# A change to a kernel

A Trainium2 kernel in raw Bass. Each change is traced through the code before it is run; then its result is given, and at the end why.

## The inputs

From the reference program:

~~~python
D_MODEL = 1024
BATCH = 1
SEQ = 256
DEPTH = 2
HEAD_DIM = 64
RWKV_DIM = 3 * D_MODEL // 8
CONV_DIM = D_MODEL // 4
ATTN_DIM = D_MODEL - RWKV_DIM - CONV_DIM
RWKV_HEADS = RWKV_DIM // HEAD_DIM
CONV_GROUPS = CONV_DIM // HEAD_DIM
ATTN_HEADS = ATTN_DIM // HEAD_DIM
DECAY_LORA = 32
ICLR_LORA = 32
VRES_LORA = 16
GATE_LORA = 64
RWKV_IN = 3 * RWKV_DIM + DECAY_LORA + ICLR_LORA + GATE_LORA
CONV_IN = 3 * CONV_DIM
ATTN_IN = 3 * ATTN_DIM
N_IN = RWKV_IN + CONV_IN + ATTN_IN
CONV_WIDTH = 3
DILATED_PATTERNS = ((128, 1), (512, 4), (2048, 16))
ATTN_BLOCK = 128
DIL_SPAN = ATTN_BLOCK * 16
ROPE_THETA = 10000.0
D_FF = 3584
N_EXPERTS = 8
TOP_K = 2
MOE_BLOCK = 128
N_DENSE = (DEPTH + 1) // 2
N_MOE = DEPTH // 2
NORM_EPS = 1e-6
GN_EPS = 64e-5
kernel_name = 'hybrid_rwkv7_shortconv_dilatedattn_moe'
~~~

The reference program's inputs, by name, type and shape:

~~~text
x: float32 [1, 256, 1024]
mix_norm: float32 [2, 1024]
w_in: float32 [2, 1024, 3200]
tshift_mu: float32 [2, 1280]
vres_w_in: float32 [1, 1024, 16]
vres_mu: float32 [1, 16]
vres_v0: float32 [1, 384]
vres_v2: float32 [1, 16, 384]
decay_w0: float32 [2, 384]
decay_w2: float32 [2, 32, 384]
iclr_a0: float32 [2, 384]
iclr_a2: float32 [2, 32, 384]
gate_g2: float32 [2, 64, 384]
k_k: float32 [2, 384]
k_a: float32 [2, 384]
r_k: float32 [2, 6, 64]
ln_x_w: float32 [2, 384]
ln_x_b: float32 [2, 384]
conv_w: float32 [2, 3, 256]
conv_out_norm: float32 [2, 4, 64]
q_norm: float32 [2, 64]
k_norm: float32 [2, 64]
attn_out_norm: float32 [2, 6, 64]
w_o: float32 [2, 1024, 1024]
ffn_norm: float32 [2, 1024]
dense_wg: float32 [1, 1024, 3584]
dense_wu: float32 [1, 1024, 3584]
dense_wd: float32 [1, 3584, 1024]
router: float32 [1, 1024, 8]
moe_wg: float32 [1, 8, 1024, 3584]
moe_wu: float32 [1, 8, 1024, 3584]
moe_wd: float32 [1, 8, 3584, 1024]
~~~

## The kernel

This version passes the check below. Parts that the changes do not touch are left out, as marked.

~~~python
from contextlib import ExitStack
import numpy as np
import concourse.bass as bass
from concourse import mybir
F32 = mybir.dt.float32
F32R = mybir.dt.float32r
I32 = mybir.dt.int32
U32 = mybir.dt.uint32
U8 = mybir.dt.uint8
ALU = mybir.AluOpType
ACT = mybir.ActivationFunctionType
AX = mybir.AxisListType
P = 128
D = 1024
T = 256
L = 2
KT = D // P
RW = 384
NRT = RW // P
# ... lines 20 to 23 left out
NE = 8
C = 64
NC = T // C
CW = 512
NJ = F // CW
HALF = KT * CW // 2
SLOTS = 6
FIRST_OVER = 4
PIECE = HALF // 2
PIECES = 4
# ... lines 34 to 55 left out
        at, n = CONST_COLS[name]
# ... lines 57 to 77 left out
    seen = np.zeros((T, T))
# ... lines 79 to 100 left out
def decoder_trunk(nc, x, consts, masks, params, lora, vres_v2, w_in, vres_w, w_o, dense_wg, dense_wu, dense_wd,
                  router, gains, moe_wg, moe_wu, moe_wd, h_rows, out):
    with ExitStack() as ctx:
        def sem(name):
            return ctx.enter_context(nc.semaphore(name))
        ring = ctx.enter_context(nc.sbuf_tensor("ring", [P, SLOTS, HALF], F32))
# ... lines 107 to 111 left out
        flag = ctx.enter_context(nc.sbuf_tensor("flag", [P, 1], I32))
# ... lines 113 to 117 left out
        w_hi = ctx.enter_context(nc.sbuf_tensor("w_hi", [P, PIECES, PIECE], F32R))
        w_lo = ctx.enter_context(nc.sbuf_tensor("w_lo", [P, PIECES, PIECE], F32R))
        acts_hi = ctx.enter_context(nc.sbuf_tensor("acts_hi", [P, KT * T], F32R))
        acts_lo = ctx.enter_context(nc.sbuf_tensor("acts_lo", [P, KT * T], F32R))
        da_hi = ctx.enter_context(nc.sbuf_tensor("da_hi", [P, 4 * T], F32R))
        da_lo = ctx.enter_context(nc.sbuf_tensor("da_lo", [P, 4 * T], F32R))
        psum = ctx.enter_context(nc.psum_tensor("bank", [P, 8, 512], F32))
        bank = [psum[:, b, :] for b in range(8)]
        h_hi, h_lo = (a[:, :].rearrange("p (k t) -> p k t", k=KT) for a in (acts_hi, acts_lo))
# ... lines 127 to 151 left out
        pT = keep.take(22 * T).rearrange("p (k t) -> p k t", k=22)
# ... lines 153 to 159 left out
        g_gate = keep.take(NRT * T).rearrange("p (i t) -> p i t", i=NRT)
        bonus = keep.take(NRT * T).rearrange("p (i t) -> p i t", i=NRT)
# ... lines 162 to 189 left out
        u_tok, y_cross, y_tok = lv, lt, p1
# ... lines 191 to 214 left out
        def const(name, rows=P):
            at, n = CONST_COLS[name]
            return cst[0:rows, at:at + n]
        def param(l, name, i=0):
            at = l * N_PARAM + PARAM_COLS[name][0] + i
            return prm[:, at:at + 1]
        def spread(ap, n):
            return ap.rearrange("p (a m) -> p a m", a=1).to_broadcast([ap.shape[0], n, ap.shape[1]])
        def stretch(ap, n):
            return ap.rearrange("p (m a) -> p m a", a=1).to_broadcast([ap.shape[0], ap.shape[1], n])
# ... lines 225 to 243 left out
        ident = const("ident")
# ... lines 245 to 253 left out
        ring_in = [sem(f"ring_in{s}") for s in range(SLOTS)]
        hi_ready = sem("hi_ready")
        lo_ready = sem("lo_ready")
        pc_free = sem("pc_free")
# ... lines 258 to 269 left out
        conv_root = sem("conv_root")
# ... lines 271 to 276 stand in the diff
        h_ready = sem("h_ready")
# ... lines 278 to 328 left out
        gn_root = sem("gn_root")
# ... lines 330 to 335 stand in the diff
        ex_done = sem("ex_done")
# ... lines 337 to 343 left out
        att_out = sem("att_out")
        wo_done = sem("wo_done")
        wo_added = sem("wo_added")
# ... lines 347 to 360 left out
        flag_ready = sem("flag_ready")
# ... lines 362 to 393 left out
        CHUNKS = (4, 5, 6, 2, 0, 1, 3)
# ... lines 395 to 408 left out
        SPLIT_IN = (4, 5, 2, 0, 1)
        TOGETHER = (4, 5, 2, 0)
        UNIT_BANKS = {4: (0, 0, 1, 1), 5: (2, 2, 3, 3), 6: (0, 1, 0), 2: (2, 2, 3, 3), 0: (0, 0, 1, 1), 1: (2, 3, 0, 1),
# ... lines 412 to 420 stand in the diff
        def bank_place(l, u):
# ... lines 422 to 436 left out
        stream = []
        for l in range(L):
            us = units(l)
            for place, ch in enumerate(CHUNKS):
                if ch in SPLIT_IN:
                    stream += [("in", l, ch, hf, (lo_ready, IN0[l, ch] + 2 * hf + 2)) for hf in range(2)]
# ... lines 443 to 450 stand in the diff
        slot_of, count_of, before = [], [], []
        filled, user, at_slot = [0] * SLOTS, [None] * SLOTS, FIRST_OVER
        for n, item in enumerate(stream):
            if item[0] == "o" and stream[n - 1][0] == "in":
# ... lines 455 to 461 left out
        halves = {item[:4]: n for n, item in enumerate(stream)}
# ... lines 463 to 471 left out
        def half_cols(slot):
            return ring[:, slot, :].rearrange("p (k c) -> p k c", k=KT // 2)
        def half_rows(slot):
            return ring[:, slot, :].rearrange("p (i c) -> p i c", i=2)
        SUM_BANKS = (7, 5, 3, 5)
        WO_BANKS = (0, 1, 6, 7)
        TURN_AT = 2
        ROWS_BANKS = ((2, 3), (4, 0))
# ... lines 480 to 487 stand in the diff
            sp.dma_start(cst[:, 0:2 * P], consts[:, 0:2 * P]).then_inc(ident_in, 16)
# ... lines 489 to 502 stand in the diff
                if before[n] is not None:
                    sp.wait_ge(*stream[before[n]][4])
                    if stream[before[n]][0] == "in" and kind != "in" and slot >= FIRST_OVER:
                        mixers_done(l)
                w = {"in": w_in[l], "o": w_o[l], "g": dense_wg[0], "u": dense_wu[0], "d": dense_wd[0]}[kind]
                fetch(kind, slot, w, j, hf).then_inc(ring_in[slot], 16)
                if n == 1:
                    sp.dma_start(cst[:, 2 * P:N_CONST], consts[:, 2 * P:N_CONST]).then_inc(consts_in, 16)
                if n == 3:
                    sp.dma_start(mask_in, masks).then_inc(inputs_in, 16)
                    sp.dma_start(lora_w, lora.rearrange("l p n -> p l n")).then_inc(inputs_in, 16)
                    sp.dma_start(v2w[0:16, :], vres_v2).then_inc(inputs_in, 16)
                    sp.dma_start(vres_wt, vres_w.rearrange("(k p) n -> p k n", p=P)).then_inc(inputs_in, 16)
                    sp.dma_start(router_w, router.rearrange("(k p) n -> p k n", p=P)).then_inc(inputs_in, 16)
            def load_expert(e, i):
                kind, j, hf = EXPERT[i]
                w = {"g": moe_wg, "u": moe_wu, "d": moe_wd}[kind]
                fetch(kind, e_slot[i], w[e], j, hf).then_inc(ring_in[e_slot[i]], 16)
# ... lines 521 to 550 left out
            def then(ins):
                pool_steps[0] += 1
                ins.then_inc(pool_step, 1)
                pool.wait_ge(pool_step, pool_steps[0])
# ... lines 555 to 623 left out
        def _(pe):
# ... lines 625 to 640 left out
            def three(out_, a_hi, a_lo, b_hi, b_lo, first, final, **kw):
                pe.matmul(out_, a_hi, b_hi, start=first, stop=False, **kw)
                pe.matmul(out_, a_hi, b_lo, start=False, stop=False, **kw)
                return pe.matmul(out_, a_lo, b_hi, start=False, stop=final, **kw)
# ... lines 645 to 653 left out
            def sum_squares(n, k, frees=0):
                pe.wait_ge(sq_ready, KT * (n - 1) + k + 1)
                for b in range(2):
                    last = pe.matmul(bank[SUM_BANKS[n]][:, b:b + 1], hT[:, k, b * P:(b + 1) * P], ones[:, 0:1],
                                     start=k == b == 0, stop=k == KT - 1, skip_group_check=True)
                    if frees and b == 0:
                        last.then_inc(pc_free, frees)
                if k == KT - 1:
                    last.then_inc(ss_ready, 1)
            def spread_rms(n):
                pe.wait_ge(ms_ready, n + 1)
                for b in range(2):
                    last = mm(bank[SUM_BANKS[n]][:, T + b * P:T + (b + 1) * P], rms[:, b:b + 1].to_broadcast([P, P]), ident)
                last.then_inc(rn_ready, 1)
            conv_sq = [pT[:, 14, :], pT[:, 15, :]]
# ... lines 669 to 682 stand in the diff
                ns = [halves[("in", l, ch, hf)] for hf in range(2)]
                if first and ch in SPLIT_IN:
                    pe.wait_ge(lo_ready, IN0[l, ch] + 4)
                elif first:
                    for m in ns:
                        pe.wait_ge(ring_in[slot_of[m]], count_of[m])
                b, _, seen = bank_place(l, u)
                if seen:
                    pe.wait_ge(unit_kept, UNIT0[l] + seen)
                b = bank[b]
                for k in range(KT):
                    w = half_cols(slot_of[ns[k // 4]])[:, k % 4, :]
                    if ch in SPLIT_IN:
                        ws = slice(k % 2 * CW + n % 4 * P, k % 2 * CW + (n % 4 + 1) * P)
# ... lines 697 to 706 left out
            def project_together(l, ch, mine, us0, hooks):
                for q in range(PIECES):
                    pe.wait_ge(lo_ready, IN0[l, ch] + q + 1)
                    if q == 0:
                        seen = max(bank_place(l, us0 + i)[2] for i in range(len(mine)))
                        if seen:
                            pe.wait_ge(unit_kept, UNIT0[l] + seen)
                    for i in range(2):
# ... lines 715 to 728 left out
                        for m, (kind, n) in enumerate(mine):
                            b, at, _ = bank_place(l, us0 + m)
                            o = bank[b][:, at:at + T]
                            first, final = k == 0 and m % 2 == 0, k == KT - 1
                            if kind == "cm":
                                ws = slice(i * CW + n % 4 * P, i * CW + (n % 4 + 1) * P)
                                last = three(o, w_hi[:, q, ws], w_lo[:, q, ws], h_hi[:, k, :], h_lo[:, k, :],
                                             first, final, skip_group_check=True)
                            else:
                                ws, hs = slice(i * CW + 2 * P, i * CW + 4 * P), slice(n * P, (n + 1) * P)
                                last = three(o, h_hi[:, k, hs], h_lo[:, k, hs], w_hi[:, q, ws], w_lo[:, q, ws],
                                             first, final, skip_group_check=True)
                    last.then_inc(pc_free, 1)
                    if q in hooks:
                        hooks[q]()
            def lora_product(kind, l, banks):
                for i in range(NRT):
                    o = bank[banks[i // 2]][:, i % 2 * T:i % 2 * T + T]
                    cols = slice(i * P, (i + 1) * P)
                    if kind == "v":
                        last = mm(o, v2w[0:16, cols], pv[0:16, :])
                    else:
# ... lines 751 to 766 stand in the diff
                    last = pe.transpose(bank[b][:, i * P:(i + 1) * P], src[:, i, u * P:(u + 1) * P], ident)
                last.then_inc(tok_done, 1)
            def recurrence(l):
                kT, vT, rT = pT[:, 3:6, :], pT[:, 6:9, :], pT[:, 0:3, :]
# ... lines 771 to 887 left out
                def outputs(chunks, lhs, rhs, first):
                    for h in range(HEADS):
                        for c in chunks:
                            q = c % 2 * C
                            last = pe.matmul(bank[(5, 2)[c // 2]][q:q + C, h * HD:(h + 1) * HD], block_of(lhs, h, c),
                                             token_block(rhs, h, c), start=first and h == 0, stop=not first,
                                             skip_group_check=True)
# ... lines 895 to 929 left out
                spread_conv(l)
# ... lines 931 to 953 stand in the diff
                for t in range(2):
# ... lines 955 to 1017 left out
            for l in range(L):
# ... lines 1019 to 1041 left out
                for u, unit in enumerate(us):
                    ch = CHUNKS[unit[0]]
# ... lines 1044 to 1059 left out
                    if at == ("cm", 14):
                        pe.wait_ge(bonus_in, l + 1)
                        for i in range(NRT):
# ... lines 1063 to 1073 stand in the diff
                        sum_squares(1, 2 * j - 2)
# ... lines 1075 to 1078 left out
                else:
# ... lines 1080 to 1085 left out
                    def columns(kind, j):
                        if j:
                            pe.wait_ge(ds_done if kind == "g" else da_ready, j)
                        for q in range(4):
                            pe.wait_ge(lo_ready, DENSE0 + 4 * place_of[(kind, j)] + q + 1)
                            for i in range(2):
                                k = 2 * q + i
                                if kind == "g" and j == k == 0:
                                    pe.wait_ge(h_high, KT + 1)
                                    for low in range(2):
                                        if low:
                                            pe.wait_ge(h_low, KT + 1)
                                        for t in range(4):
                                            ws = slice(t * P, (t + 1) * P)
# ... lines 1100 to 1104 left out
                                for t in range(4):
                                    ws = slice(i * CW + t * P, i * CW + (t + 1) * P)
# ... lines 1107 to 1110 left out
                    def down_piece(j, q, dts):
                        for dt in dts:
                            ws = slice(dt * P, (dt + 1) * P)
# ... lines 1114 to 1259 left out
            pe.wait_ge(flag_ready, 1)
# ... lines 1261 to 1264 left out
        def _(act):
            steps = [0]
            def then(ins):
                steps[0] += 1
                ins.then_inc(act_step, 1)
                act.wait_ge(act_step, steps[0])
            def copy(o, i, **kw):
                return act.activation(o, i, ACT.Copy, **kw)
            def high_h(n, ks=range(KT)):
                for k in ks:
                    act.wait_ge(h_ready, KT * n + k + 1)
                    copy(h_hi[:, k, :], hT[:, k, :]).then_inc(h_high, 1)
            def split_in(l, ch, pieces=range(4)):
                for q in pieces:
                    n = halves[("in", l, ch, q // 2)]
                    if q % 2 == 0:
# ... lines 1281 to 1286 stand in the diff
                    act.activation(hT[:, 4 * hf + 2 * b:4 * hf + 2 * b + 2, :].rearrange("p k t -> p (k t)"), bank[ROWS_BANKS[hf][b]][:, :], ACT.Square,
                                   accum_out=row_sums[:, 2 * hf + b:2 * hf + b + 1]).then_inc(row_squared, 1)
                for b in range(2):
                    copy(x_tok[:, b, 512 * hf:512 * (hf + 1)], bank[ROWS_BANKS[hf][b]][:, :]).then_inc(act_turned, 1)
            def norm(n, ready, between=None):
# ... lines 1292 to 1307 stand in the diff
                scratch = hT.rearrange("p (b k) t -> p b (k t)", b=2)
# ... lines 1309 to 1353 left out
            def recurrence(l):
# ... lines 1355 to 1392 left out
                copy(p1[:, RW:2 * RW], bank[5][:, 0:RW]).then_inc(p1_kept, 1)
# ... lines 1394 to 1411 left out
                act.wait_ge(bonus_ready, l + 1)
# ... lines 1413 to 1424 stand in the diff
                    last = act.activation(o_sq[:, b, h, :], o_tok[:, b, h, :], ACT.Square,
# ... lines 1426 to 1436 left out
            def keep_probs(l, h):
                act.wait_ge(tp_done, HEADS * l + h + 1)
                copy(probs_t, bank[3][:, 0:3 * P]).then_inc(tp_kept, 1)
            def dense_split(kind, j, pieces=range(4)):
                for q in pieces:
                    n = halves[(kind, 0, j, q // 2)]
                    if q % 2 == 0:
                        act.wait_ge(ring_in[slot_of[n]], count_of[n])
                    act.wait_ge(pc_free, DENSE0 + 4 * place_of[(kind, j)] + q + 1)
                    copy(w_hi[:, q, :], ring[:, slot_of[n], q % 2 * PIECE:(q % 2 + 1) * PIECE]).then_inc(
                        hi_ready, 1)
            def split(kind, j, at1, pieces=range(4)):
                for q in pieces:
                    c = 4 * place_of[(kind, j)] + q
                    h = c // 2
                    if q % 2 == 0:
                        act.wait_ge(ring_in[e_slot[h]], at1 * (16 * FILLS) + e_count[h])
                    act.wait_ge(pc_free, at1 * PIECES_E + (MOE0 + c + 1))
                    raw = ring[:, e_slot[h], c % 2 * PIECE:(c % 2 + 1) * PIECE]
                    copy(w_hi[:, q, :], raw).then_inc(hi_ready, 1)
            for l in range(L):
# ... lines 1458 to 1498 left out
                for kind, n in [("cm", n) for n in (4, 5, 6, 7, 12, 13, 14, 15)]:
                    keep_unit(l, kind, n)
                    if (kind, n) == ("cm", 5):
                        act.wait_ge(cs_ready, l + 1)
                        then(act.activation(inv_w.rearrange("p i (c t) -> p i c t", c=NC), w65[:, :, :, 1:C + 1],
                                            ACT.Exp, scale=DECAY))
# ... lines 1505 to 1525 stand in the diff
                        if j:
# ... lines 1527 to 1530 left out
                    def dense_high(j):
                        act.wait_ge(da_ready, j + 1)
                        if j:
                            last_user = ("d", j - 1) if j < NJ - 1 else ("u", j)
                            act.wait_ge(pc_free, PIECES + DENSE0 + 4 * (place_of[last_user] + 1))
                        copy(da_parts(j)[0], dense_act).then_inc(da_high, 1)
# ... lines 1537 to 1605 left out
            act.wait_ge(flag_ready, 1)
# ... lines 1607 to 1610 left out
        def _(dve):
            steps = [0]
            def then(ins):
                steps[0] += 1
                ins.then_inc(dve_step, 1)
                dve.wait_ge(dve_step, steps[0])
            TT = dve.tensor_tensor
            TS = dve.tensor_scalar
            STT = dve.scalar_tensor_tensor
            def split_in(l, ch, pieces=range(4)):
                for q in pieces:
                    n = halves[("in", l, ch, q // 2)]
# ... lines 1623 to 1632 stand in the diff
                dve.wait_ge(rn_ready, n + 1)
                for k in range(KT):
# ... lines 1635 to 1642 stand in the diff
                def keep_x(i):
                    dve.wait_ge(x_turned, i + 1)
                    TS(xT[:, 2 * i:2 * i + 2, :].rearrange("p k t -> p (k t)"), bank[TURN_BANKS[i]][:, :], 1.0, None,
# ... lines 1646 to 1674 left out
            def head_factor(n, b, first, second, ops):
                dve.wait_ge(hs_sum, n + 1)
                then(TS(head_rn[0:SEL_ROWS, :], bank[b][0:SEL_ROWS, 0:T], first, second, *ops))
                dve.reciprocal(head_rn[0:SEL_ROWS, :], head_rn[0:SEL_ROWS, :]).then_inc(hs_rec, 1)
            def recurrence(l):
                def copied(ap, mask, b):
                    return dve.copy_predicated(by_six(ap), spread(mask, 6), by_six(bank[b][:, 0:QUAD]))
# ... lines 1682 to 1687 stand in the diff
                    masked(0, e, "strict", 4 + e)
# ... lines 1689 to 1692 left out
                dve.wait_ge(gram_done, 6 * l + 5)
# ... lines 1694 to 1699 stand in the diff
                        keep_output(l, lev - 2)
# ... lines 1701 to 1725 left out
                def add_u(c):
# ... lines 1727 to 1731 left out
                    TT(by_parity(u_tok), psum[q:q + C, 6:8, 0:NRT * HD].rearrange("p e (i d) -> p e i d", i=NRT),
                       by_parity(p1), ALU.add).then_inc(u_ready, 1)
                def scale_conv(i):
                    dve.wait_ge(conv_spread, l + 1)
                    return STT(pT[:, 10 + i, :], pT[:, 12 + i, :], param(l, "conv_g", i),
                               bank[3][:, i * T:(i + 1) * T], ALU.mult, ALU.mult)
# ... lines 1738 to 1743 left out
                keep_output(l, 5)
# ... lines 1745 to 1754 stand in the diff
                dve.wait_ge(y_done, l + 1)
# ... lines 1756 to 1761 left out
                then(dve.tensor_reduce(mean, y3, AX.X, ALU.add))
                then(TS(mean, mean, 1.0 / HD, None, ALU.mult))
                then(TT(y3, y3, stretch(mean, HD), ALU.subtract))
# ... lines 1765 to 1781 stand in the diff
                nmax = small[:, 80 + 2 * (a % 2):82 + 2 * (a % 2)]
# ... lines 1783 to 1785 left out
                if h == HEADS - 1:
                    TS(conv_rms, bank[2][:, 3 * P:3 * P + 8], 1.0 / HD, NORM_EPS, ALU.mult, ALU.add).then_inc(conv_kept, 1)
                STT(pr, bank[2][:, 0:3 * P], HD ** -0.5, const("bias"), ALU.mult, ALU.add).then_inc(sc_read, 1)
# ... lines 1789 to 1791 left out
                TS(nmax, nmax, -1.0, None, ALU.mult).then_inc(mx_ready, 1)
# ... lines 1793 to 1805 left out
            def dense_split(kind, j, pieces=range(4)):
                for q in pieces:
                    n = halves[(kind, 0, j, q // 2)]
                    dve.wait_ge(hi_ready, DENSE0 + 4 * place_of[(kind, j)] + q + 1)
                    TT(w_lo[:, q, :], ring[:, slot_of[n], q % 2 * PIECE:(q % 2 + 1) * PIECE],
                       w_hi[:, q, :].bitcast(F32), ALU.subtract).then_inc(lo_ready, 1)
            def split(kind, j, at1, pieces=range(4)):
                for q in pieces:
                    c = 4 * place_of[(kind, j)] + q
                    dve.wait_ge(hi_ready, at1 * PIECES_E + (MOE0 + c + 1))
                    raw = ring[:, e_slot[c // 2], c % 2 * PIECE:(c % 2 + 1) * PIECE]
                    TT(w_lo[:, q, :], raw, w_hi[:, q, :].bitcast(F32), ALU.subtract).then_inc(lo_ready, 1)
            dve.memset(spare[:, 0:T], 0.0).then_inc(warm_set, 1)
            dve.memset(gn_eps, GN_EPS)
            dve.memset(eps, NORM_EPS).then_inc(eps_set, 1)
# ... lines 1821 to 1827 stand in the diff
                if l:
                    gain0 = N_PARAM * l + PARAM_COLS["ffn_norm"][0]
                    TT(router_w, router_w, stretch(prm[:, gain0:gain0 + KT], NE), ALU.mult).then_inc(router_set, 1)
                split_in(l, 5)
# ... lines 1832 to 1846 left out
                shift(l, pT[:, 9:10, :], lambda i: param(l, "mu", 9), tmp1, lora_in).then_inc(lora_ready, 1)
# ... lines 1848 to 1899 left out
                else:
                    dve.wait_ge(lora_kept, LORA0[l] + 4)
                    then(TT(tmp1, v_first, vT, ALU.subtract))
                    then(TT(tmp1, tmp1, bonus, ALU.mult))
                    then(TT(vT, vT, tmp1, ALU.add))
                dve.wait_ge(hs_bc, 2 * l + 2)
                TT(kk[:, 0:2, :], kk[:, 0:2, :], bank[5][:, :].rearrange("p (i t) -> p i t", i=2), ALU.mult)
# ... lines 1907 to 1912 stand in the diff
                for i in range(NRT):
                    STT(aT[:, i, :].rearrange("p (c t) -> p c t", c=NC),
                        kk[:, i, :].rearrange("p (c t) -> p c t", c=NC), -1.0, w65[:, i, :, 0:C],
# ... lines 1916 to 1935 stand in the diff
                        if j:
                            dve.wait_ge(da_low, j)
                        for i in range(2):
                            cs = slice(i * 512, (i + 1) * 512)
                            last = TT(dense_act[:, cs], dense_sil[:, cs], bank[2 + i][:, :], ALU.mult)
                        last.then_inc(da_ready, 1)
                    def dense_low(j):
                        dve.wait_ge(da_ready, j + 1)
                        dve.wait_ge(da_high, j + 1)
                        TT(da_parts(j)[1], dense_act, da_parts(j)[0].bitcast(F32), ALU.subtract).then_inc(da_low, 1)
# ... lines 1946 to 1965 left out
            def per(ap):
                return ap.rearrange("p (b e) -> p b e", b=2)
            sel, logits, first, second, cand, gates = (cols(16 * n) for n in range(6))
            top1, top2, at_, g1, g2 = (cols(128 + 2 * n, 2) for n in range(5))
            rank, cmax, rank_first = cols(144), cols(162, 1), cols(164, 2)
# ... lines 1971 to 1983 left out
            TT(sel, first, second, ALU.add).then_inc(route_sel, 1)
            dve.wait_ge(row_squared, 4)
            TT(rms, row_sums[:, 0:2], row_sums[:, 2:4], ALU.add).then_inc(ss_ready, 1)
# ... lines 1987 to 1999 left out
            then(STT(rank_first, per(bank[6][:, 0:16])[:, :, 0], 1.0, per(sel)[:, :, 0], ALU.add, ALU.mult))
# ... lines 2001 to 2016 stand in the diff
                then(dve.reciprocal(g1, g1))
                then(TT(g2, e2, g1, ALU.mult))
                then(TT(per(gates), per(first), stretch(g1, NE), ALU.mult))
                then(TT(per(cand), per(second), stretch(g2, NE), ALU.mult))
                then(TT(gates, gates, cand, ALU.add))
            def moe_pass(p):
                def place_tokens():
                    hot16 = onehot.rearrange("p b e s -> p (b e) s")
                    TT(hot16, spread(const("iota"), 2 * NE), stretch(rank, P), ALU.is_equal).then_inc(oh_ready, 1)
# ... lines 2026 to 2031 left out
                def gathered(at1):
                    for f in range(2):
                        dve.wait_ge(ga_kept, at1 * 2 + (f + 1))
                        fs = slice(f * CW, (f + 1) * CW)
                        TT(xg_lo[:, fs], bank[1 + 2 * f][:, :], xg_hi[:, fs].bitcast(F32), ALU.subtract).then_inc(
# ... lines 2037 to 2070 left out
                if p:
                    then(TS(rank, rank, -float(P), None, ALU.add))
                    place_tokens()
                    gathered(first)
# ... lines 2075 to 2080 stand in the diff
                pairs = bank[7][:, 0:2 * NE].rearrange("p (e n) -> p e n", e=NE)
                for hf in range(2):
                    TS(slot_half[:, hf:hf + 1], pairs[:, NE - 1, 0:1], 2.0, float(hf), ALU.mult, ALU.add)
# ... lines 2084 to 2131 left out
~~~

## The check

Each version is built for the chip and then run in the instruction-level simulator with its race detector on. The run must end, and the outputs must be finite and agree with the reference within bounds. A version can fail by a data race, a semaphore race, a deadlock, NaN or inf, wrong values, a read of memory that it has not written, or a refusal by the build. The simulator fills memory that was never written with NaN and refuses most reads of bytes that still belong to an earlier tile.

## Change 1, to the kernel above

~~~diff
--- before.py
+++ after.py
@@ -271,6 +271,9 @@
         conv_ready = sem("conv_ready")
         conv_spread = sem("conv_spread")
         conv_out = sem("conv_out")
+        conv_high = sem("conv_high")
+        y_high = sem("y_high")
+        y_low = sem("y_low")
         o_squared = sem("o_squared")
         mask_set = sem("mask_set")
         rn_ready = sem("rn_ready")
@@ -330,6 +333,7 @@
         yn_ready = sem("yn_ready")
         yt_done = sem("yt_done")
         y_out = sem("y_out")
+        yb_ready = sem("yb_ready")
         sc_done = sem("sc_done")
         sc_read = sem("sc_read")
         mx_ready = sem("mx_ready")
@@ -412,9 +416,11 @@
                       3: (2, 3, 0, 1)}
         SINGLE = (10, 11)
         SINGLE0 = (0, 10)
-        IN0 = {(l, ch): l * 4 * (len(SPLIT_IN) + 3 * NJ) + 4 * i
+        IN0 = {(l, ch): l * 4 * (len(SPLIT_IN) + 2 + 3 * NJ) + 4 * i
                for l in range(L) for i, ch in enumerate(SPLIT_IN)}
-        DENSE0 = 4 * len(SPLIT_IN)
+        WO0 = [l * 4 * (len(SPLIT_IN) + 2 + 3 * NJ) + 4 * len(SPLIT_IN) for l in range(L)]
+        WO_ORDER = (3, 4, 5, 6, 7, 0, 1, 2)
+        DENSE0 = 4 * len(SPLIT_IN) + KT
         MOE0 = 2 * DENSE0 + 4 * 3 * NJ
         def singles(l):
             return [u for u in units(l) if CHUNKS[u[0]] not in TOGETHER]
@@ -443,8 +449,9 @@
                 else:
                     seen = SINGLE0[l] + max(i for i, u in enumerate(singles(l)) if u[0] == place) + 1
                     stream += [("in", l, ch, hf, (unit_done, seen)) for hf in range(2)]
-            for ch in range(2):
-                stream += [("o", l, ch, hf, (wo_done, 4 * l + 2 * (ch + 1))) for hf in range(2)]
+            for two in (1, 2, 3, 0):
+                seen = max(WO_ORDER.index(2 * two), WO_ORDER.index(2 * two + 1)) + 1
+                stream += [("o", l, two, 0, (lo_ready, WO0[l] + seen))]
             if l == 0:
                 for place, (kind, j) in enumerate(ORDER):
                     stream += [(kind, l, j, hf, (lo_ready, DENSE0 + 4 * place + 2 * hf + 2)) for hf in range(2)]
@@ -480,8 +487,6 @@
         TURN_BANKS = (2, 3, 4, 5)
         WARM = 5
         N_INPUTS = 5
-        RWKV = range(0, NRT)
-        y_tiles = [0, 1, 2, 10, 11, 16, 17, 18]
         block = ctx.enter_context(nc.Block())
         @block.sync
         def _(sp):
@@ -489,14 +494,14 @@
             sp.dma_start(x_tok, x.rearrange("(b p) d -> p b d", p=P)).then_inc(x_in, 16)
             sp.dma_start(prm, params).then_inc(params_in, 16)
             def fetch(kind, slot, w, j, hf):
-                if kind == "d":
-                    r0 = CW * j + hf * 2 * P
+                if kind in "do":
+                    r0 = (CW if kind == "d" else 2 * P) * j + hf * 2 * P
                     return sp.dma_start(half_rows(slot), w[r0:r0 + 2 * P, :].rearrange("(i p) n -> p i n", p=P))
                 lo, hi = CW * j, min(CW * (j + 1), w.shape[1])
                 rows = w[hf * 4 * P:(hf + 1) * 4 * P, lo:hi]
                 return sp.dma_start(half_cols(slot)[:, :, 0:hi - lo], rows.rearrange("(k p) n -> p k n", p=P))
             def mixers_done(l):
-                sp.wait_ge(y_out, l + 1)
+                sp.wait_ge(y_out, NRT * (l + 1))
                 sp.wait_ge(att_out, NRT * (l + 1))
             for n, (kind, l, j, hf, _) in enumerate(stream):
                 slot = slot_of[n]
@@ -669,14 +674,14 @@
             def head_sum(n, tiles, b):
                 for t, sq in enumerate(tiles):
                     last = mm(bank[b][0:SEL_ROWS, 0:T], selin[:, t, :], sq, t == 0, t == len(tiles) - 1)
+                    if t == 0 and n % 2:
+                        last.then_inc(pc_free, PIECES)
                 last.then_inc(hs_sum, 1)
             def head_spread(n, n_tiles, banks):
                 pe.wait_ge(hs_root, n + 1)
                 for t in range(n_tiles):
                     last = mm(bank[banks[t // 2]][:, t % 2 * T:t % 2 * T + T], selout[:, t, :],
                               head_rn[0:SEL_ROWS, :])
-                    if t == 0 and n % 2:
-                        last.then_inc(pc_free, PIECES)
                 last.then_inc(hs_bc, 1)
             def project(l, place, kind, n, first, final, u):
                 ch = CHUNKS[place]
@@ -751,16 +756,15 @@
                         r0, r1 = {"w": (0, 32), "a": (32, 64), "g": (64, 128)}[kind]
                         last = mm(o, lora_w[r0:r1, l, cols], lora_in[r0:r1, :])
                 last.then_inc(lora_done, 1)
-            def out_weights(l, ch):
-                for hf in range(2):
-                    n = halves[("o", l, ch, hf)]
-                    pe.wait_ge(ring_in[slot_of[n]], count_of[n])
-            def out_products(l, ms, tiles, first=False):
-                for k in tiles:
-                    for m in ms:
-                        w = half_cols(slot_of[halves[("o", l, m // 4, k // 4)]])[:, k % 4, m % 4 * P:(m % 4 + 1) * P]
-                        last = pe.matmul(bank[WO_BANKS[m // 2]][:, m % 2 * T:(m % 2 + 1) * T], w, pT[:, y_tiles[k], :],
-                                         start=first and m % 2 == 0, stop=k == NRT - 1, skip_group_check=True)
+            def out_tile(l, i, ms, final=False):
+                k = WO_ORDER[i]
+                pe.wait_ge(lo_ready, WO0[l] + i + 1)
+                pe.wait_ge(y_low, KT * l + i + 1)
+                for m in ms:
+                    ws = slice(m * P, (m + 1) * P)
+                    last = three(bank[WO_BANKS[m // 2]][:, m % 2 * T:(m % 2 + 1) * T], w_hi[:, i % 4, ws],
+                                 w_lo[:, i % 4, ws], h_hi[:, k, :], h_lo[:, k, :], i == 0 and m % 2 == 0, final,
+                                 skip_group_check=True)
                 return last
             def token_major(src, u, b):
                 for i in range(NRT):
@@ -931,23 +935,20 @@
                 pe.wait_ge(u_ready, 3 * l + 3)
                 outputs((2, 3), gram[2], u_tok, False).then_inc(y_done, 1)
                 pe.wait_ge(yc_kept, 3 * l + 3)
-                out_weights(l, 0)
-                out_weights(l, 1)
-                pe.wait_ge(conv_out, l + 1)
-                out_products(l, range(KT), (3,), True)
+                out_tile(l, 0, range(KT)).then_inc(pc_free, 1)
                 turn_output(l)
-                out_products(l, range(KT), (4,))
-                for i in range(NRT):
-                    pe.wait_ge(att_out, NRT * l + i + 1)
-                    out_products(l, range(KT), (5 + i,))
-                    if i == 0:
-                        pe.wait_ge(yn_ready, l + 1)
-                        for u in range(2):
-                            for i in range(NRT):
-                                at = i % 2 * T + u * P
-                                last = pe.transpose(bank[4 + i // 2][:, at:at + P],
-                                                    y_tok[:, u * RW + i * P:u * RW + (i + 1) * P], ident)
-                        last.then_inc(yt_done, 1)
+                out_tile(l, 1, range(KT)).then_inc(pc_free, 1)
+                out_tile(l, 2, range(KT)).then_inc(pc_free, 1)
+                pe.wait_ge(yn_ready, l + 1)
+                pe.wait_ge(y_low, KT * l + 4)
+                for u in range(2):
+                    for i in range(NRT):
+                        at = i % 2 * T + u * P
+                        last = pe.transpose(bank[4 + i // 2][:, at:at + P],
+                                            y_tok[:, u * RW + i * P:u * RW + (i + 1) * P], ident)
+                last.then_inc(yt_done, 1)
+                out_tile(l, 3, range(KT)).then_inc(pc_free, 1)
+                out_tile(l, 4, range(KT)).then_inc(pc_free, 1)
             def spread_conv(l):
                 pe.wait_ge(conv_ready, l + 1)
                 pe.wait_ge(o_ready, HEADS * l + HEADS)
@@ -1063,11 +1064,15 @@
                             last = mm(bank[(4, 7)[i // 2]][:, i % 2 * T:i % 2 * T + T], const("pair"), tmp2[:, i, :])
                         last.then_inc(bonus_sum, 1)
                 recurrence(l)
-                pe.wait_ge(y_out, l + 1)
+                out_tile(l, 5, range(KT)).then_inc(pc_free, 1)
                 for j in range(4):
                     for m in (2 * j, 2 * j + 1):
-                        last = out_products(l, (m,), RWKV)
-                    last.then_inc(wo_done, 1)
+                        out_tile(l, 6, (m,))
+                        last = out_tile(l, 7, (m,), True)
+                    if j < 3:
+                        last.then_inc(wo_done, 1)
+                    else:
+                        last.then_inc(pc_free, 2)
                     if j and l:
                         turn_rows(j - 1)
                     elif j:
@@ -1281,6 +1286,12 @@
                         act.wait_ge(ring_in[slot_of[n]], count_of[n])
                     act.wait_ge(pc_free, IN0[l, ch] + q + 1)
                     copy(w_hi[:, q, :], ring[:, slot_of[n], q % 2 * PIECE:(q % 2 + 1) * PIECE]).then_inc(hi_ready, 1)
+            def split_out(l, i):
+                k = WO_ORDER[i]
+                n = halves[("o", l, k // 2, 0)]
+                act.wait_ge(ring_in[slot_of[n]], count_of[n])
+                act.wait_ge(pc_free, WO0[l] + i + 1)
+                copy(w_hi[:, i % 4, :], ring[:, slot_of[n], k % 2 * PIECE:(k % 2 + 1) * PIECE]).then_inc(hi_ready, 1)
             def keep_rows(hf):
                 act.wait_ge(pe_turned, hf + 1)
                 for b in range(2):
@@ -1292,16 +1303,17 @@
                 done, base, tiles = ready
                 if n == 2:
                     between(range(0, 2))
+                if n == 1:
+                    between(range(0, 1))
                 for i in range(KT // tiles):
                     act.wait_ge(done, base + i + 1)
                     ks = slice(tiles * i, tiles * (i + 1))
                     act.activation(hT[:, ks, :], xT[:, ks, :], ACT.Square).then_inc(sq_ready, tiles)
-                    if n % 2 and i < 2:
-                        between(range(2 * i, 2 * i + 2))
+                    if n == 1 and i == 0:
+                        between(range(1, 2))
                 act.wait_ge(ss_ready, n + 1)
                 act.activation(rms, bank[SUM_BANKS[n]][:, 0:2], ACT.Sqrt, bias=eps, scale=1.0 / D).then_inc(rt_ready, 1)
-                if n == 2:
-                    between(range(2, 3))
+                between(range(2, 3))
             def first_norm():
                 act.wait_ge(eps_set, 1)
                 act.activation(root_of, eps, ACT.Sqrt)
@@ -1413,12 +1425,21 @@
                 for i in range(NRT):
                     last = act.activation(bonus[:, i, :], bonus[:, i, :], ACT.Identity, bias=param(l, "ln_b", i))
                 last.then_inc(bonus_biased, 1)
+                for i in range(2):
+                    act.wait_ge(conv_out, 2 * l + i + 1)
+                    copy(h_hi[:, 3 + i, :], pT[:, 10 + i, :]).then_inc(conv_high, 1)
                 act.wait_ge(ot_done, l + 1)
                 for i in range(NRT):
-                    act.activation(pT[:, 16 + i, :], bank[(4, 3)[i // 2]][:, i % 2 * T:i % 2 * T + T], ACT.Identity,
+                    act.activation(h_hi[:, 5 + i, :], bank[(4, 3)[i // 2]][:, i % 2 * T:i % 2 * T + T], ACT.Identity,
                                    scale=param(l, "out_g", i)).then_inc(att_out, 1)
                 act.wait_ge(gn_var, l + 1)
                 act.activation(small[:, 64:76], small[:, 64:76], ACT.Sqrt, bias=gn_eps, scale=1.0 / HD).then_inc(gn_root, 1)
+                for i in (4, 5, 6):
+                    split_out(l, i)
+                for i in range(NRT):
+                    act.wait_ge(y_out, NRT * l + i + 1)
+                    copy(h_hi[:, i, :], pT[:, i, :]).then_inc(y_high, 1)
+                split_out(l, 7)
             def output_squares(l, h):
                 act.wait_ge(o_ready, HEADS * l + h + 1)
                 for b in range(2):
@@ -1505,21 +1526,23 @@
                         act.activation(w65, w65, ACT.Exp, scale=-DECAY).then_inc(w_ready, 1)
                     if (kind, n) == ("cm", 12):
                         root(2 * l + 1)
+                    if n in (7, 12, 13, 14):
+                        split_out(l, (7, 12, 13, 14).index(n))
                 recurrence(l)
                 if l:
-                    act.wait_ge(y_out, L)
                     act.dma_start(gain_rows, gains).then_inc(gain_in, 16)
-                    for i in range(2):
-                        act.wait_ge(wo_added, 4 * l + i + 1)
-                        split("g", 0, 0, range(2 * i, 2 * i + 2))
+                    split("g", 0, 0, range(0, 2))
                     for hf in range(2):
                         keep_rows(hf)
+                    split("g", 0, 0, range(2, 4))
                     act.wait_ge(ss_ready, 4)
                     act.activation(rms, rms, ACT.Sqrt, bias=eps, scale=1.0 / D).then_inc(rt_ready, 1)
                 else:
                     norm(1, (wo_added, 0, 2), lambda pieces: dense_split("g", 0, pieces))
                 if l == 0:
-                    high_h(1)
+                    high_h(1, range(0, 3))
+                    dense_split("g", 0, range(3, 4))
+                    high_h(1, range(3, KT))
                 if l == 0:
                     def dense_silu(j):
                         act.wait_ge(pc_free, PIECES + DENSE0 + 4 * (place_of[("g", j)] + 1))
@@ -1623,10 +1646,16 @@
                     dve.wait_ge(hi_ready, IN0[l, ch] + q + 1)
                     TT(w_lo[:, q, :], ring[:, slot_of[n], q % 2 * PIECE:(q % 2 + 1) * PIECE],
                        w_hi[:, q, :].bitcast(F32), ALU.subtract).then_inc(lo_ready, 1)
+            def split_out(l, i):
+                k = WO_ORDER[i]
+                n = halves[("o", l, k // 2, 0)]
+                dve.wait_ge(hi_ready, WO0[l] + i + 1)
+                TT(w_lo[:, i % 4, :], ring[:, slot_of[n], k % 2 * PIECE:(k % 2 + 1) * PIECE],
+                   w_hi[:, i % 4, :].bitcast(F32), ALU.subtract).then_inc(lo_ready, 1)
             def h_low_part(n, k):
                 dve.wait_ge(h_high, KT * n + k + 1)
                 TT(h_lo[:, k, :], hT[:, k, :], h_hi[:, k, :].bitcast(F32), ALU.subtract).then_inc(h_low, 1)
-            def norm(n, l, gain):
+            def norm(n, l, gain, between):
                 rn = bank[SUM_BANKS[n]][:, T:2 * T]
                 dve.wait_ge(rt_ready, n + 1)
                 dve.reciprocal(rms, rms).then_inc(ms_ready, 1)
@@ -1635,8 +1664,8 @@
                     STT(hT[:, k, :], xT[:, k, :], param(l, gain, k), rn, ALU.mult, ALU.mult).then_inc(h_ready, 1)
                     if k:
                         h_low_part(n, k - 1)
-                    if n == 2 and k in (2, 5):
-                        split_in(l, 4, range(k // 3 + 2, k // 3 + 3))
+                    if k in (2, 5):
+                        between(range(k // 3 + 2, k // 3 + 3))
                 h_low_part(n, KT - 1)
                 dve.wait_ge(h_ready, KT * (n + 1))
             def first_norm():
@@ -1682,6 +1711,7 @@
                 def masked(n, e, mask, b):
                     return TT(by_six(half(gram[n], e)), by_six(bank[b][:, 0:QUAD]), spread(const(mask), 6), ALU.mult)
                 largest_score(l, 0)
+                split_out(l, 2)
                 dve.wait_ge(inv_init, 2 * l + 2)
                 dve.wait_ge(gram_done, 6 * l + 2)
                 for e in range(2):
@@ -1694,6 +1724,7 @@
                 for e in range(2):
                     last = masked(3, e, "incl", 6 + e)
                 last.then_inc(g4_kept, 1)
+                split_out(l, 3)
                 for lev in range(1, 6):
                     if lev >= 2:
                         largest_score(l, lev - 1)
@@ -1745,10 +1776,14 @@
                 dve.wait_ge(conv_root, l + 1)
                 dve.reciprocal(conv_rms, conv_rms).then_inc(conv_ready, 1)
                 add_u(3)
-                scale_conv(0)
+                scale_conv(0).then_inc(conv_out, 1)
                 scale_conv(1).then_inc(conv_out, 1)
                 dve.wait_ge(on_root, l + 1)
                 then(dve.reciprocal(out_ss, out_ss))
+                for i in range(2):
+                    dve.wait_ge(conv_high, 2 * l + i + 1)
+                    TT(h_lo[:, 3 + i, :], pT[:, 10 + i, :], h_hi[:, 3 + i, :].bitcast(F32),
+                       ALU.subtract).then_inc(y_low, 1)
                 TT(o12, o12, stretch(out_ss, HD), ALU.mult).then_inc(on_ready, 1)
                 y3 = y_tok.rearrange("p (a d) -> p a d", d=HD)
                 mean, var = small[:, 108:120], small[:, 64:76]
@@ -1765,17 +1800,32 @@
                 sq3 = y_cross.rearrange("p (a d) -> p a d", d=HD)
                 then(TT(sq3, y3, y3, ALU.mult))
                 dve.tensor_reduce(var, sq3, AX.X, ALU.add).then_inc(gn_var, 1)
+                def att_low(i):
+                    dve.wait_ge(att_out, NRT * l + i + 1)
+                    STT(h_lo[:, 5 + i, :], bank[(4, 3)[i // 2]][:, i % 2 * T:i % 2 * T + T], param(l, "out_g", i),
+                        h_hi[:, 5 + i, :].bitcast(F32), ALU.mult, ALU.subtract).then_inc(y_low, 1)
+                att_low(0)
                 dve.wait_ge(gn_root, l + 1)
                 then(dve.reciprocal(var, var))
                 TT(y3, y3, stretch(var, HD), ALU.mult).then_inc(yn_ready, 1)
+                att_low(1)
+                att_low(2)
+                split_out(l, 4)
+                split_out(l, 5)
                 dve.wait_ge(yt_done, l + 1)
                 dve.wait_ge(bonus_biased, l + 1)
                 for i in range(NRT):
-                    last = STT(pT[:, i, :], bank[4 + i // 2][:, i % 2 * T:(i % 2 + 1) * T], param(l, "ln_w", i),
-                               bonus[:, i, :], ALU.mult, ALU.add)
-                then(last)
-                TT(pT[:, 0:3, :], pT[:, 0:3, :], g_gate, ALU.mult).then_inc(y_out, 1)
-                dve.wait_ge(y_out, l + 1)
+                    STT(pT[:, i, :], bank[4 + i // 2][:, i % 2 * T:(i % 2 + 1) * T], param(l, "ln_w", i),
+                        bonus[:, i, :], ALU.mult, ALU.add).then_inc(yb_ready, 1)
+                for i in range(NRT):
+                    dve.wait_ge(yb_ready, NRT * l + i + 1)
+                    TT(pT[:, i, :], pT[:, i, :], g_gate[:, i, :], ALU.mult).then_inc(y_out, 1)
+                dve.wait_ge(y_out, NRT * (l + 1))
+                for i in range(NRT):
+                    dve.wait_ge(y_high, NRT * l + i + 1)
+                    TT(h_lo[:, i, :], pT[:, i, :], h_hi[:, i, :].bitcast(F32), ALU.subtract).then_inc(y_low, 1)
+                split_out(l, 6)
+                split_out(l, 7)
             def largest_score(l, h):
                 a = HEADS * l + h
                 pr = probs[a % 2]
@@ -1821,7 +1871,7 @@
             dve.wait_ge(params_in, 16)
             for l in range(L):
                 if l:
-                    norm(2, l, "mix_norm")
+                    norm(2, l, "mix_norm", lambda pieces: split_in(1, 4, pieces))
                 else:
                     first_norm()
                 rT, kT, vT = pT[:, 0:3, :], pT[:, 3:6, :], pT[:, 6:9, :]
@@ -1907,6 +1957,8 @@
                 TT(kk[:, 2, :], kk[:, 2, :], bank[6][:, 0:T], ALU.mult).then_inc(hs_used, 1)
                 dve.wait_ge(hs_used, 2 * l + 2)
                 then(TT(a_gate, kk, a_gate, ALU.mult))
+                split_out(l, 0)
+                split_out(l, 1)
                 dve.wait_ge(bonus_sum, l + 1)
                 TT(bonus[:, 0:2, :], bank[4][:, :].rearrange("p (i t) -> p i t", i=2), vT[:, 0:2, :], ALU.mult)
                 TT(bonus[:, 2, :], bank[7][:, 0:T], vT[:, 2, :], ALU.mult).then_inc(bonus_ready, 1)
@@ -1916,20 +1968,22 @@
                         ALU.mult, ALU.mult)
                 TT(bT, a_gate, inv_w, ALU.mult).then_inc(rw_ready, 1)
                 recurrence(l)
+                first_pieces = (lambda pieces: split("g", 0, 0, pieces)) if l else (
+                    lambda pieces: dense_split("g", 0, pieces))
+                first_pieces(range(0, 1))
                 for j in range(4):
-                    dve.wait_ge(wo_done, 4 * l + j + 1)
+                    if j < 3:
+                        dve.wait_ge(wo_done, 3 * l + j + 1)
+                    else:
+                        dve.wait_ge(pc_free, PIECES + WO0[l] + KT)
                     two = xT[:, 2 * j:2 * j + 2, :]
                     TT(two, two, bank[WO_BANKS[j]][:, :].rearrange("p (k t) -> p k t", k=2), ALU.add).then_inc(
                         wo_added, 1)
-                    if j < 2:
-                        pieces = range(2 * j, 2 * j + 2)
-                        if l:
-                            split("g", 0, 0, pieces)
-                        else:
-                            dense_split("g", 0, pieces)
+                    if j == 0:
+                        first_pieces(range(1, 2))
                 dve.wait_ge(wo_added, 4 * l + 4)
                 if l == 0:
-                    norm(1, 0, "ffn_norm")
+                    norm(1, 0, "ffn_norm", lambda pieces: dense_split("g", 0, pieces))
                     def dense_multiply(j):
                         dve.wait_ge(ds_done, j + 1)
                         dve.wait_ge(pc_free, PIECES + DENSE0 + 4 * (place_of[("u", j)] + 1))
@@ -2001,16 +2055,18 @@
             STT(hot_first, spread(const("iota"), 2), 1.0, stretch(rank_first, P), ALU.add,
                 ALU.is_equal).then_inc(hot_ready, 1)
             normal_rows(1)
-            others = cand
-            counts = bank[6][:, 16:24].rearrange("p (b e) -> p b e", b=1).to_broadcast([P, 2, NE])
-            then(TT(per(others), counts, stretch(const("token"), NE), ALU.add))
-            then(STT(others, bank[6][:, 0:16], -2.0, others, ALU.mult, ALU.add))
-            then(TT(rank, sel, others, ALU.mult))
-            then(TT(rank, others, rank, ALU.subtract))
-            TT(rank, rank, bank[6][:, 0:16], ALU.add)
-            then(dve.tensor_reduce(cmax, bank[6][:, 16:24], AX.X, ALU.max))
-            TS(flag[:, :], cmax, float(P), None, ALU.is_gt).then_inc(flag_ready, 1)
-            dve.wait_ge(flag_ready, 1)
+            split("g", 0, 0, range(2, 3))
+            def finish_ranks():
+                others = cand
+                counts = bank[6][:, 16:24].rearrange("p (b e) -> p b e", b=1).to_broadcast([P, 2, NE])
+                then(TT(per(others), counts, stretch(const("token"), NE), ALU.add))
+                then(STT(others, bank[6][:, 0:16], -2.0, others, ALU.mult, ALU.add))
+                then(TT(rank, sel, others, ALU.mult))
+                then(TT(rank, others, rank, ALU.subtract))
+                TT(rank, rank, bank[6][:, 0:16], ALU.add)
+                then(dve.tensor_reduce(cmax, bank[6][:, 16:24], AX.X, ALU.max))
+                TS(flag[:, :], cmax, float(P), None, ALU.is_gt).then_inc(flag_ready, 1)
+                dve.wait_ge(flag_ready, 1)
             def work_out_gates():
                 dve.wait_ge(route_exp, 1)
                 then(TS(g1, e2, 1.0, None, ALU.add))
@@ -2075,6 +2131,8 @@
                     split("g", 0, first)
                 else:
                     gathered(first)
+                    split("g", 0, 0, range(3, 4))
+                    finish_ranks()
                     place_tokens()
                 split("u", 0, first)
                 dve.wait_ge(pairs_done, p + 1)
~~~

### Trace

1. Hunks in order.
   - New semaphores `conv_high`, `y_high`, `y_low`, `yb_ready`.
   - Piece numbers: `IN0` stride gains 8, new `WO0`, `WO_ORDER`, and `DENSE0` = 28.
   - Stream: four "o" items of 256 rows each, released by `lo_ready`.
   - `fetch` treats "o" like "d". `mixers_done` waits for `y_out` NRT*(l+1).
   - The `pc_free` += 4 moves from `head_spread` to `head_sum`.
   - `out_tile` replaces `out_products`, using `w_hi/w_lo`, `h_hi/h_lo`, banks 0, 1, 6, 7.
   - PE tail is reordered, `wo_done` falls to 3 per layer, and the last increment is `pc_free` += 2.
   - ACT: `split_out`, copies into `h_hi`, new `between` placement, a changed gain DMA.
   - DVE: `split_out`, `h_lo` tiles, `att_low`, per-tile y output, and `finish_ranks` deferred.

2. Piece arithmetic. Layer 0 input pieces are 0..19, output pieces 20..27 (`WO0` = 20), and dense starts at 28 = `4 * len(SPLIT_IN) + KT`. `WO0[1]` is 28 + 12*NJ + 20 and `MOE0` is 56 + 12*NJ, which equals `WO0[1]` + 8. `pc_free` gains 6 from tiles 0..5 and 2 at j = 3, so 8 per layer. All bases are multiples of 4, so slot i % 4 agrees with the global piece number.

3. Ring shapes and slots. `HALF` is 2048, and `half_rows` gives 2 rows of 1024. Item `two` covers k = 2*two and 2*two+1, and `k % 2 * PIECE` selects one of them. Release values are: two=1, max(7,0)+1 = 8; two=2, 3; two=3, 5; two=0, 7. Each is the later use, so no half is overwritten early. There are four "o" items, as before. Part of the slot assignment is left out. Fourteen input halves starting at slot 4 would place chunk 3 in slots 4 and 5, and four "o" items would take 0..3 behind chunks 0 and 1. On that reading `split_out(0)` does not wait on a slot held by chunk 3.

4. Does ACT deadlock at n == 7? It waits for `pc_free` >= 21, and 20 becomes 24 only at `head_sum(2l+1)`. The printed ACT loop has no square between 7 and `root` at 12. PE units 12..15 use banks 2, 3, 0, 1, whose earlier units 4..7 ACT has already kept. So PE can reach the sum. The producer of the squares and the exact placement are left out. If `head_sum` fell inside chunk 1, would weights be overwritten? ACT reaches `split_out(l, 0)` only after `keep_unit(l, kind, n)` for cm 7, the last reader of chunk 1, and later writes follow. That closes the overwrite.

5. Buffers `h_hi/h_lo` as y tiles. Chunk 3 is absent from `SPLIT_IN`, and ACT writes `h_hi[:, 3 + i]` after chunk 1's products. The DVE order of `y_low` increments is conv 3, 4, attention 5, 6, 7, then y 0, 1, 2: exactly `WO_ORDER`, eight per layer. Every `h_lo` write waits for `conv_high`, `att_out` or `y_high`.

6. Waits of the recurrence tail.
   - Tile 0 needs `lo_ready` 21 and `y_low` 1.
   - ACT `split_out(4)` waits for 25, met by tile 0; 5 needs tile 1; 6 needs tile 2, whose `y_low` 3 comes from `att_low(0)`.
   - `att_low(0)` needs `att_out`, issued by ACT before these splits. `gn_root` also precedes them on ACT, so DVE passes to `yn_ready`.
   - DVE `split_out(4)` and `(5)` need only tiles 0 and 1 freed.
   - PE transposes, raises `yt_done`, then runs tiles 3 and 4.
   - DVE makes y, ACT copies it, and `split_out(7)` waits for 28, met by tile 3. No cycle.

7. PSUM. Tile 0 starts banks 0, 1, 6, 7 with `i == 0 and m % 2 == 0`; odd m writes columns whose bits that start cleared, so the shared bank is right by the Trainium skill's PSUM page on zero regions. Earlier DVE reads of banks 6 and 7 by `add_u(3)` precede `y_low` 1. `scale_conv(1)` reads bank 3 before the instruction that raises `y_low` 1, so `turn_output` comes after it. The new transposes write bank 4 after `pe.wait_ge(y_low, KT * l + 4)`, past `att_low(1)`; bank 3 is not touched by them.

8. Can ACT and DVE read bank 4 together? `att_low(0)` waits only for `att_out` 1, while ACT's i = 1 may still read the other half of bank 4. The PSUM page of the Trainium skill says such a read-read pair collides on silicon. DVE normally arrives after a long chain of mean and variance operations, but no printed wait orders the two. The bytes are only read, so no value conflict exists. This remains open as a bank-conflict risk if the check treats two reads as one.

9. Layer 0 handover. `between(range(0,1))` needs 29 = 4 + 20 + 5, tile 4 done. Piece 1 needs tile 5. Piece 2 needs 31; `pc_free` jumps from 30 to 32 only after the last out product, so `high_h(1, range(0, 3))` after it cannot overwrite y tiles in use. DVE's k = 5 split needs piece 3, which ACT issues after `h_ready` for k = 0..2. `h_low_part(3)` needs `h_high`, which ACT issues after piece 3, needing from DVE only `h_ready` for k = 3, which DVE issues before `h_low_part(3)`. No cycle. For j = 3, DVE waits for 4 + 20 + 8 = 32, the final increment.

10. Overlay and gains. `mixers_done` now needs three `y_out`, the last after all y reads of the transposes. The removed ACT wait for `y_out` L is replaced by the loop `act.wait_ge(y_out, NRT * l + i + 1)`, reaching 6 before the gain DMA.

11. Router part. `finish_ranks` still reads `sel` and `bank[6]`, but after `gathered(first)`, so PE may already run the first g products. Whether those write bank 6 is decided in left-out lines. `cand` is scratch in both helpers, and `rank` is ready before `place_tokens()`. DVE's piece 2 and piece 3 splits need ACT splits that follow `keep_rows`; DVE raises `ss_ready` before them, and ACT's splits precede its wait on it. No cycle is visible. `flag_ready` still occurs once.

12. Weighing. All printed counts and orders close. Two soft spots remain: the simultaneous bank 4 reads in step 8, and bank 6 in step 11. The riskiest new access is the transpose write over bank 4, closed by `pe.wait_ge(y_low, KT * l + 4)`. The forecast is a pass; if it fails, a PSUM race is the likeliest form.

Verdict before the run: it passes the check (chance of passing: 77 in 100).

### Result

The version failed with a data race.

~~~text
PsumBankConflict: PSUM bank conflict (core 0): DVE READ(bank) and the earlier Activation READ(bank) both use PSUM bank 4, partitions 0-31, and nothing orders them: the earlier instruction is Activation instruction #141 and engine DVE is only synchronized with Activation instructions through #140.
Prior Instruction I-10337 : ACT Activation out=[dt.float32r@acts_hi_set+1536:[[2048, 128], [1, 256]]] in=[dt.float32@bank_set+2304:[[4096, 128], [1, 256]], 0, dt.float32@arena_set+2748:[[26100, 128], [1, 1]], 0] func=ActivationFunctionType.Identity  update:S[att_out]++1
Current Instruction I-12833 : DVE TensorScalarPtr wait:S[att_out]>=1 out=[dt.float32r@acts_lo_set+1280:[[2048, 128], [1, 256]]] in=[dt.float32@bank_set+2048:[[4096, 128], [1, 256]], dt.float32@arena_set+2747:[[26100, 128], [1, 1]], dt.float32@acts_hi_set+1280:[[2048, 128], [1, 256]]] op0=AluOpType.mult reverse0=False op1=AluOpType.subtract reverse1=False apply_transpose=False is_tensor_scalar_addr=False is_scalar_tensor_tensor=True is_tensor_tensor_scan=False negate_second_output=False  update:S[y_low]++1
~~~

## Trying a fix

Step 8 found it: Activation #141 is the `i = 1` read of bank 4 at 2304, and `att_low(0)` reads 2048 after `att_out>=1`, synchronized through #140. The wait must count both bank 4 reads; `att_low(2)` uses bank 3 and keeps its count.

~~~diff
--- before.py
+++ after.py
@@ -1802,5 +1802,5 @@
                 dve.tensor_reduce(var, sq3, AX.X, ALU.add).then_inc(gn_var, 1)
                 def att_low(i):
-                    dve.wait_ge(att_out, NRT * l + i + 1)
+                    dve.wait_ge(att_out, NRT * l + max(i + 1, 2))
                     STT(h_lo[:, 5 + i, :], bank[(4, 3)[i // 2]][:, i % 2 * T:i % 2 * T + T], param(l, "out_g", i),
                         h_hi[:, 5 + i, :].bitcast(F32), ALU.mult, ALU.subtract).then_inc(y_low, 1)
~~~

The waits become 2, 2 and 3 per layer, so both Activation reads of bank 4 end before the first vector read; the third Activation read uses bank 3. Activation issues all three copies before waiting for `gn_var`, and none needs `y_low`, so no cycle is added. The third increment follows the two counted ones on its engine. What remains is a hidden second fault, chiefly the later bank 6 reads in `finish_ranks`. Chance of passing: 77 in 100.

The patched version passed the check.

The pass confirms that counting both bank 4 reads removes this conflict and that no second fault shows in the simulator; the patched version was not run on a chip. This is a cure, giving up only the overlap of `att_low(0)` with the `i = 1` copy. The forecast's "none needs `y_low`" holds only for the copies' own waits. They wait for `ot_done`, which the left-out body of `turn_output` presumably raises, and `turn_output` follows `out_tile(l, 0)`, which needs the first `y_low`. That increment is raised before `att_low`, so there is still no cycle.

## Why change 1 failed

The rule that decides the case is per bank and quadrant, not per address, and it counts a ScalarE read against a VectorE read. The Trainium skill's PSUM page states it.

In the printed lines before the change, only ACT read these attention tiles out of bank 4. The next DVE read there followed `gn_root`, which ACT raises after all three of its copies. `att_low(0)` stands ahead of that wait.

The same page reports a hardware error and wrong data in colliding reads, so the unpatched version risks both on a chip whenever the two reads overlap.

The trace in hindsight. Step 8 found the pair and that "no printed wait orders the two", then discounted it with "The bytes are only read, so no value conflict exists". The PSUM page says that colliding readers mostly get wrong data. The step also leaned on DVE arriving late and left open whether two reads count, though the page it cited measures ScalarE-read with VectorE-read as a collision.

`(4, 3)[i // 2]` in both ACT's loop and `att_low`, set against `i + 1` in the wait, settled the matter before the run.

Step 12 kept the bank 4 reads as a soft spot, yet wrote "All printed counts and orders close", forecast a pass and named the transpose write over bank 4 as the riskiest access. That write is ordered by `y_low`; the read by `att_low(0)` was the risky one.

The other soft spot, bank 6 in `finish_ranks`, is unchanged in the patched version. Its pass shows no fault there in the simulator.

To carry over. When a change adds a second engine's access to a PSUM bank, it must be ordered against every access of the other engine to the same bank and quadrant, not only against the one to the matching tile. Two reads by different engines count as a conflict.
